# A change to a kernel

A Trainium2 kernel in Tile. Each change is traced through the code before it is run; then its result is given, and at the end why.

## The inputs

From the reference program:

~~~python
D_MODEL = 1024
BATCH = 1
SEQ = 1024
DEPTH = 1
GRID_W = 64
CTX_LEN = 256
EPS = 1e-6
SSD_HEADS = 16
SSD_HEAD_DIM = 64
SSD_INNER = SSD_HEADS * SSD_HEAD_DIM
SSD_GROUPS = 2
SSD_HPG = SSD_HEADS // SSD_GROUPS
SSD_STATE = 128
SSD_CONV = 3
SSD_CHUNK = 128
BC_WIDTH = SSD_GROUPS * SSD_STATE
XBC_WIDTH = SSD_INNER + 2 * BC_WIDTH
DA_HEADS = 4
DA_QK_DIM = 64
DA_V_DIM = 2 * DA_QK_DIM
DA_INNER = DA_HEADS * DA_V_DIM
Q_BLOCK = 128
ROPE_BASE = 10000.0
ROPE_AXIS_DIM = DA_QK_DIM // 2
MIX_WIDTH = SSD_INNER + DA_INNER
SPLITS = (SSD_INNER,
          SSD_INNER + XBC_WIDTH,
          SSD_INNER + XBC_WIDTH + 2 * SSD_HEADS,
          SSD_INNER + XBC_WIDTH + 2 * SSD_HEADS + DA_INNER,
          SSD_INNER + XBC_WIDTH + 2 * SSD_HEADS + 2 * DA_INNER)
IN_WIDTH = SPLITS[-1] + DA_INNER
D_FF = 2816
FFN_CONV = 3
kernel_name = 'hybrid_ssd_diffattn_dit_block'
F32 = jnp.float32
_first_inputs = setup_inputs
~~~

The reference program's inputs, by name, type and shape:

~~~text
x: float32 [1, 1024, 1024]
c: float32 [1, 1024]
ctx: float32 [1, 256, 1024]
c_ctx: float32 [1024]
w_mod: float32 [1, 1024, 6144]
b_mod: float32 [1, 6144]
norm1_g: float32 [1, 1024]
w_in: float32 [1, 1024, 4128]
conv_w: float32 [1, 3, 1536]
conv_b: float32 [1, 1536]
a_log: float32 [1, 2, 16]
dt_bias: float32 [1, 2, 16]
d_skip: float32 [1, 2, 16]
ssd_norm_g: float32 [1, 1024]
lam_q1: float32 [1, 64]
lam_k1: float32 [1, 64]
lam_q2: float32 [1, 64]
lam_k2: float32 [1, 64]
subln_g: float32 [1, 128]
w_out: float32 [1, 1536, 1024]
norm2_g: float32 [1, 1024]
w_up: float32 [1, 1024, 5632]
ffn_conv_w: float32 [1, 3, 2816]
ffn_conv_b: float32 [1, 2816]
w_down: float32 [1, 2816, 1024]
final_g: float32 [1024]
~~~

## The kernel

This version passes the check below. Parts that the changes do not touch are left out, as marked.

~~~python
import math
from contextlib import ExitStack
import numpy as np
import concourse.bass as bass
import concourse.tile as tile
from concourse import mybir
F32 = mybir.dt.float32
F32R = mybir.dt.float32r
AF = mybir.ActivationFunctionType
ALU = mybir.AluOpType
AX = mybir.AxisListType
PSUM = bass.MemoryType.PSUM
DRAM = bass.MemoryType.DRAM
P = 128
D = 1024
KT = D // P
SEQ = 1024
CTX = 256
TOK = SEQ + CTX
NT = TOK // P
CT = CTX // P
NL = SEQ // P
NH = 16
HD = 64
INNER = 1024
NG = 2
NS = 128
DA_H = 4
QK = 64
VD = 128
FF = 2816
NJ = FF // P
EPS = 1e-6
LAM_INIT = 0.8 - 0.6 * math.exp(-0.3 * 0)
GRID_W = 64
A_FILL = 0.9
ENG_B = "ppppdp"
ENG_R = "pdppdp"
LAG = 1
O_LO = "vvvv"
DG_ACT = (0, 1)
V_FIRST = 0
WM_AHEAD = 4
DEC_ACT = ()
TOK_LAG = 2
PP_BUFS = 2
VPS = 4
M_RATE = 1, 1, 1
WM_BUFS = 4
N_PRE = 4
LATE0 = 4
LATE_N = 8
F32_FROM = 2
WT_ENG = "aad"
AHEAD = 1
G_BUFS = 3
HB_BUFS = 2
Z_BUFS = 2
T_BUFS = 2
S_COST = 3.4
M_COST = 1.2
G_LONG = 3.3
G_A = 1.1
G_B = 2.3
N_EARLY = 2
E_B22 = "gvvv"
E_S1 = "vvvv"
E_T1 = "vvvv"
E_S3 = "vgvv"
E_S2 = "vvvv"
E_T2 = "vvvv"
E_T3 = "vvvv"
E_S4 = "gvvv"
E_T4 = "vgvv"
# ... lines 75 to 81 stand in the diff
D_LO = dict(B11="v", B12="v", B21="v", B22="v", T1="v", T2="v", T3="v", T4="v")
D_W = "ggggggg"
D_S = "gggg"
U_BUFS = 2
Y_STEP0 = 3
B_FILL = 1.1
U_X, U_B, U_C, U_Z, U_Q, U_K = 0, 8, 10, 12, 20, 24
def r32(ap):
    return ap.bitcast(F32)
class Prog:
    def __init__(self, tc, io, dbg=None):
        self.tc, self.nc, self.io, self.dbg = tc, tc.nc, io, dbg or {}
        self.pin = False
    def pool(self, es, name, bufs=1, side="left", space=None):
        kw = dict(name=name, bufs=bufs, reuse_waits="tile")
        if space is not None:
            kw["space"] = space
        if space is None:
            kw["side"] = side
        if space is DRAM:
            kw.pop("reuse_waits")
        return es.enter_context(self.tc.tile_pool(**kw))
    def stat_pool(self, es, name, bufs):
        p = self.pool(es, name, bufs, space=PSUM)
        return lambda n: p.tile([P, 512], F32, tag="st", name=n)
    def split(self, hi, lo, src, lo_eng=None):
        nc = self.nc
        nc.scalar.copy(hi, src)
        (lo_eng or nc.vector).tensor_tensor(out=lo, in0=src, in1=hi, op=ALU.subtract)
    def load_w(self, src, kt=KT, w=P, gain=None):
        nc, wp = self.nc, self.wp
        raw = wp.tile([P, kt, w], F32, tag="raw", bufs=self.w_raw, name="w_raw")
        hi = wp.tile([P, kt, w], F32R, tag="hi", bufs=self.w_split, name="w_hi")
        lo = wp.tile([P, kt, w], F32R, tag="lo", bufs=self.w_split, name="w_lo")
        nc.sync.dma_start(raw, src)
        if gain is not None:
            nc.gpsimd.tensor_tensor(out=raw, in0=raw, in1=gain.unsqueeze(2).broadcast_to([P, kt, w]), op=ALU.mult)
        self.split(hi, lo, raw, nc.gpsimd)
        return hi, lo
    def pe(self, ins):
        if self.pin:
            self.tc.keep_in_program_order(ins)
        return ins
    def mm(self, out, lhsT, rhs, start=True, stop=True):
        self.pe(self.nc.tensor.matmul(out, lhsT=lhsT, rhs=rhs, start=start, stop=stop))
    def mm3(self, out, lhs, rhs, first, last):
        self.mm(out, lhs[0], rhs[0], first, False)
        self.mm(out, lhs[1], rhs[0], False, False)
        self.mm(out, lhs[0], rhs[1], False, last)
    def dense(self, out, w, xhi, xlo, t0, n):
        kt = w[0].shape[1]
        for k in range(kt):
            self.mm3(out, (w[0][:, k, :], w[1][:, k, :]),
                     (xhi[:, k, t0:t0 + n], xlo[:, k, t0:t0 + n]), k == 0, k == kt - 1)
    def col_sums(self, sp, pp, src):
        *_, part = self.col_sum_steps(sp, pp, src, len(src))
        return part
    def col_sum_steps(self, sp, pp, src, n):
        nc = self.nc
        for i, s in enumerate(src):
            m = s.shape[-1]
            sq = sp.tile([P, 512], F32, name="sq", bufs=self.sq_bufs)
            nc.scalar.activation(sq[:, :m], s, AF.Square)
            yield
            if i == 0:
                ps = pp("cs_ps")
            j = i % 4
            self.pe(nc.tensor.matmul(ps[32 * j:32 * j + 32, :m], lhsT=self.ones[:, :32], rhs=sq[:, :m], start=i < 4,
                                     stop=i >= n - 4, tile_position=(0, 32 * j)))
        part = sp.tile([P, 512], F32, name="part", bufs=1)
        nc.scalar.copy(part[:, :m], ps[:, :m])
        yield part[:, :m]
    def col_rstd(self, sp, pp, part, n_feat, s0=None):
        nc = self.nc
        nb = part.shape[-1] // P
        ps = pp("cr_ps")
        rhs = self.inv32[:, 0:2] if s0 is None else self.gsel
        w = 2 if s0 is None else 4
        for b in range(nb):
            self.mm(ps[:, b * w:b * w + w], part[:, b * P:(b + 1) * P], rhs)
# ... lines 162 to 182 left out
        ps = pp("bc_ps")
        ps = ps[:, :nb * P]
        self.mm(ps, self.ones, dg[:, :nb, :].rearrange("p b t -> p (b t)"))
        return ps
    def rstd_steps(self, sp, pp, src, n, n_feat, out=None):
        for part in self.col_sum_steps(sp, pp, src, n):
            yield
        rs = self.col_rstd(sp, pp, part, n_feat)
# ... lines 191 to 200 left out
    def token_rstd(self, sp, pp, src, n_feat):
        *_, out = self.rstd_steps(sp, pp, src, len(src), n_feat)
        return out
    def build(self):
        with ExitStack() as es:
# ... lines 206 to 223 left out
            def ssd_rest():
                self.rest = True
                for _ in sd:
# ... lines 227 to 230 left out
    def run(self, at, filler, fill, drain):
        debt = 0.0
        for tile_no, gap in at:
            debt += fill * gap
            while debt > 0:
                cost = next(filler, None)
# ... lines 237 to 241 left out
    def consts(self, es):
# ... lines 243 to 248 left out
        def ld(name, shape, src=None, eng=None):
            t = cp.tile(shape, F32, name="c_" + name)
            (eng or nc.gpsimd).dma_start(t, io[name] if src is None else src)
# ... lines 252 to 255 left out
        self.masks = ld("masks", [P, 3, P], eng=nc.scalar)
# ... lines 257 to 271 left out
        self.gf = ld("gf", [P, KT])
# ... lines 273 to 319 left out
    def late_loads(self):
# ... lines 321 to 330 left out
        for i, n in enumerate(("lq1", "lk1", "lq2", "lk2")):
            nc.sync.dma_start(lamv[:, i, :], io[n].broadcast_to([P, QK]))
    def startup(self, es):
# ... lines 334 to 350 left out
        def load_x(t):
            for k in range(0, KT, 4):
                sl = (slice(None), slice(k, k + 4), slice(t * 512, (t + 1) * 512))
                nc.sync.dma_start(xl[sl], io["xT"][sl])
        parts = ((1, xc, hc, 0, CTX), (0, xl, hl, 0, 512), (0, xl, hl, 512, 512))
        srcs = [[x[:, k, t0:t0 + n] for k in range(KT)] for v, x, h, t0, n in parts]
        load_x(0)
        pms = []
        def mod_mm(g, k0, k1):
            if k0 == 0:
                pms.append(pp.tile([P, 256], F32, tag="m", name="pm"))
# ... lines 362 to 370 left out
        def mod(g):
# ... lines 372 to 376 left out
            for v in range(2):
# ... lines 378 to 383 left out
                ks = slice(4 * g, 4 * g + 4)
                nc.vector.scalar_tensor_tensor(out=self.amod[:, v, ks], in0=self.modc[:, v, 8 + 4 * g:12 + 4 * g],
                                               scalar=1.0, in1=self.g1[:, ks], op0=ALU.add, op1=ALU.mult)
        def scaled(i, rs):
            for k, xs in enumerate(srcs[i]):
                (nc.gpsimd if k % 3 == 2 else nc.vector).tensor_tensor(out=xs, in0=xs, in1=rs, op=ALU.mult)
        def modulated(g, i):
            v, x, (hi, lo), t0, n = parts[i]
            for k in range(4 * g, 4 * g + 4):
# ... lines 393 to 395 left out
                self.split(hi[:, k, t0:t0 + n], lo[:, k, t0:t0 + n], xa, nc.gpsimd if k % 2 else nc.vector)
# ... lines 397 to 434 left out
    def load_v(self, half):
        nc = self.nc
        raw = self.vwp.tile([P, KT, 272], F32, name="vraw", bufs=1)
        w = [self.vwp.tile([P, KT, 272], F32R, name=f"vw{i}", bufs=2) for i in range(2)]
        nc.sync.dma_start(raw, self.io["wV"][half])
        for k in range(0, KT, 4):
            self.split(w[0][:, k:k + 4, :], w[1][:, k:k + 4, :], raw[:, k:k + 4, :], nc.gpsimd)
        self.vws.append(w)
# ... lines 443 to 470 left out
    def inproj(self, es, e_wp):
# ... lines 472 to 474 left out
        with ExitStack() as e, ExitStack() as e_mp:
            mod_i = iter(range(32))
            def mods(n):
                for _, c in zip(range(n), mod_i):
# ... lines 479 to 491 left out
            with ExitStack() as e2:
# ... lines 493 to 495 left out
                for n, (half, i) in enumerate(order):
                    if n == 2 * n_early:
                        for _ in self.late:
# ... lines 499 to 510 left out
                    if LATE0 <= n < 2 * n_early:
                        for _ in range(LATE_N):
                            next(self.late, None)
# ... lines 514 to 517 left out
                    else:
                        self.split(*vst, pv[:, :256])
                    nc.vector.tensor_copy(dtt[:, half, i, :], pv[:, 256:272])
                    for s, v in enumerate(vst):
# ... lines 522 to 530 left out
            with ExitStack() as e2:
# ... lines 532 to 534 left out
                for pair in range(2):
                    for u0, ctx, dst in ((U_K, True, self.kd), (U_Q, False, self.qd)):
                        (ca, la), (cb, lb) = unit(u0 + 2 * pair, ctx), unit(u0 + 2 * pair + 1, ctx)
                        def put(ab, r, t0, n):
                            hi = rp.tile([P, 512], F32R, name="rhi", bufs=3)
                            lo = rp.tile([P, 512], F32R, name="rlo", bufs=3)
                            if ctx:
                                self.split(hi[:, :n], lo[:, :n], r)
# ... lines 543 to 546 left out
                            for s, t in ((0, hi), (1, lo)):
                                nc.sync.dma_start(r32(dst[pair, :, s, ab, :, t0:t0 + n]), r32(t[:, :n]))
# ... lines 549 to 552 left out
                        for t in range(2):
                            sl = slice(t * 512, (t + 1) * 512)
# ... lines 555 to 562 left out
                        if pair == 0 and ctx:
                            self.dt_prep(pp)
                        else:
                            for _ in range(4):
                                self.decay_prep(gp, *next(prep))
            for a in prep:
                self.decay_prep(gp, *a)
            with ExitStack() as e2:
# ... lines 571 to 585 left out
                for u in range(12):
# ... lines 587 to 591 left out
                    if ctx:
                        late.append((u, y))
# ... lines 594 to 663 left out
    def zproj(self, es):
        nc = self.nc
        zp = self.pool(es, "zp", 2, side="right")
        for u in range(KT):
            w = self.load_w(self.io["wU"][U_Z + u])
            for t in range(2):
                p = self.pm.tile([P, 512], F32, tag="mm", name="pz")
                sl = slice(t * 512, (t + 1) * 512)
# ... lines 672 to 681 left out
    def attention(self, es):
# ... lines 683 to 685 left out
        def load_head(h):
            pair, hh = divmod(h, 2)
            S, K = [], []
            for c in range(2):
                hc = 2 * hh + c
                s = ap.tile([P, SEQ], F32R, name="S")
                nc.sync.dma_start(r32(s), r32(self.qd[pair, hc].rearrange("a b r t -> (a b r) t")))
                k2 = []
                for part in range(2):
                    kt = ap.tile([P, TOK], F32R, name=f"K{part}")
                    for dup in range(2):
                        nc.sync.dma_start(r32(kt[dup * 64:(dup + 1) * 64, :]),
                                          r32(self.kd[pair, hc, part].rearrange("b r t -> (b r) t")))
                    k2.append(kt)
                S.append(s), K.append(k2)
            v = []
            for s in range(1 if h >= F32_FROM else 2):
                vt = ap.tile([P, NT, VD], F32R, name=f"V{s}")
                nc.sync.dma_start(r32(vt), r32(self.vd[h, s]))
                v.append(vt)
            return S, K, v
        def scores(n, c, st):
            h, qt = divmod(n, NL)
            S, K, _ = heads[h]
# ... lines 710 to 714 left out
            acc = self.s0[:, qt, h:h + 1] if c == 0 else st[:, 4:5]
            nc.vector.tensor_reduce(out=st[:, c:c + 1], in_=sc, axis=AX.X, op=ALU.max, negate=True)
            nc.scalar.activation(et, sc, AF.Exp, bias=st[:, c:c + 1], accum_out=acc)
# ... lines 718 to 725 left out
        def transpose(n, w, wt, gi):
# ... lines 727 to 735 left out
            else:
                self.split(hi, lo, tr[:, :m, :])
# ... lines 738 to 752 left out
        wt, done, prev = None, None, None
        for n in range(n_all + 2):
# ... lines 755 to 761 left out
            if done is not None:
                values(*done)
                done = None
# ... lines 765 to 773 left out
            if prev is not None:
                if m % 2 == 0:
                    wt = [[ap.tile([P, 4, 256], F32R, name=f"wt{s}", bufs=4) for s in range(2)] for _ in range(3)]
# ... lines 777 to 780 left out
                if m % 2 == 1:
                    done = (m, wt)
                yield n, G_A if long else G_B
            prev = (n, st, [e0, e1]) if n < n_all else None
    def ssd(self, es):
# ... lines 786 to 801 left out
        def state(d, i, prev, xw, bt):
# ... lines 803 to 805 left out
            for g in range(NG):
                sl = slice(g * 512, (g + 1) * 512)
# ... lines 808 to 831 left out
        def main(c, g):
            i, cs, ks = c + CT, slice(c * P, (c + 1) * P), slice(4 * g, 4 * g + 4)
# ... lines 834 to 848 left out
            def go():
                xg = slice(g * 512, (g + 1) * 512)
# ... lines 851 to 862 left out
                for d, st in ((0, self.Hf), (1, hb)):
# ... lines 864 to 871 left out
                    ts.append(t)
# ... lines 873 to 883 left out
                late.append((yg, zc, ks, cs, e[5]))
                yield M_COST * 0.85
                if len(late) > LAG:
                    yield from finish()
            return go
        def finish():
            yg, zc, ks, cs, e = late.pop(0)
            pt = self.pm.tile([P, 4, P], F32, tag="mm", name="yt")
            for q in range(4):
                self.pe(nc.tensor.transpose(pt[:, q, :], yg[:, q * P:(q + 1) * P], self.ident))
            if e is nc.gpsimd:
                y = sp.tile([P, 4, P], F32, name="yt")
                nc.scalar.copy(y, pt)
            else:
                y = pt
            e.tensor_tensor(out=zc, in0=y, in1=zc, op=ALU.mult)
            nc.sync.dma_start(self.yd[ks, :, cs].rearrange("k p t -> p k t"), zc)
            yield M_COST * 0.43
# ... lines 902 to 904 left out
        for c in range(NL):
            units += [(main, (c, 0)), (main, (c, 1))]
            if c < NL - 1:
                units.append((fwd, (c + CT, c)))
        ready = []
        for n in range(len(units) + AHEAD):
            if n < len(units):
# ... lines 912 to 914 left out
                ready.append(f(*a))
            if n >= AHEAD:
                yield from ready.pop(0)()
        while late:
            yield from finish()
    def mixffn(self, es, ssd_rest, e_pm):
        nc, io = self.nc, self.io
        sls = [slice(t * 512, (t + 1) * 512) for t in range(2)]
        e_o, e_p2, e_x1, e_mx, e_ysl, e_ysr, e_ffn, e_ep, e_tp1 = (ExitStack() for _ in range(9))
# ... lines 924 to 935 left out
        for t in range(2):
            yo = [yop.tile([P, DA_H, 512], F32R, name=f"yo{i}") for i in range(2)]
            rc = self.col_rstd(op, p2, self.col_sums(op, p2, os[t]), VD, self.s0[:, 4 * t:4 * t + 4, :])
            for h, o in enumerate(os[t]):
# ... lines 940 to 942 left out
                self.split(yo[0][:, h, :], yo[1][:, h, :], o, nc.gpsimd if O_LO[h] == "g" else None)
            yos.append(yo)
# ... lines 945 to 958 left out
        def step(gen, n=1):
            r = None
            for _ in range(n):
                r = next(gen, r)
            return r
# ... lines 964 to 968 left out
        for dt in range(KT):
            wa = self.load_w(io["wO"][dt][:, 8:12, :], kt=4)
            nc.sync.dma_start(x1[:, dt, :], io["xT"][:, dt, :])
            for t in range(2):
# ... lines 973 to 976 left out
                if 2 * dt + t >= Y_STEP0:
                    y0 = step(yp) or y0
        *_, y0 = [y0] + list(yp)
# ... lines 980 to 983 left out
        st = bank = lambda name: pu.tile([P, 512], F32, tag="b", name=name)
        tpool = [self.pool(es, "tp0", 4)]
        wp = self.pool(es, "wu")
        def operand(t):
            return [tpool[t].tile([P, 4, 512], F32R, tag="T", name=f"T{i}") for i in range(2)]
        def raw_w(src):
            raw = wp.tile([P, KT, P], F32, name="wraw", bufs=4)
            raw = raw[:, :src.shape[1], :]
            nc.sync.dma_start(raw, src)
            return raw
        def parts(src, lo_eng=None):
            kt = src.shape[1]
            hi, lo = (wp.tile([P, 4, P], F32R, name=n, bufs=3)[:, :kt, :] for n in ("whi", "wlo"))
            self.split(hi, lo, src, lo_eng or nc.gpsimd)
            return hi, lo
        def product(out, w, T, first, last):
            kt = w[0].shape[1]
            for k in range(kt):
                self.mm3(out, (w[0][:, k, :], w[1][:, k, :]), (T[0][:, k, :], T[1][:, k, :]),
                         first and k == 0, last and k == kt - 1)
        yp = y_prep(1, self.pool(e_ysl, "ysl"), st)
        def mix(t, ysr, each, half=lambda: None):
            ys, rs = ysr
            for dt in range(KT):
                raw = raw_w(io["wO"][dt][:, 0:8, :])
                p = bank("pb")
                for c in range(2):
                    ks = slice(4 * c, 4 * c + 4)
                    product(p, parts(raw[:, ks, :]), [y[:, ks, :] for y in ys], c == 0, c == 1)
# ... lines 1013 to 1024 left out
        def split_t(T, k, src, eng):
            self.split(T[0][:, k, :], T[1][:, k, :], src, eng)
# ... lines 1027 to 1029 left out
        got = {}
        def each0(dt):
            step(n2[0])
        def half0():
            got["y"] = step(yp) or got.get("y")
        def each1(dt):
            step(n2[1])
            if dt > 2:
                return
            rs = step(n2[0])
            if dt == 2:
                for T, k0 in ((B11, 0), (B21, 4)):
                    for k in range(4):
                        norm2(0, k0 + k, rs)
                        split_t(T, k, x1[:, k0 + k, sls[0]], nc.gpsimd if k % 2 else nc.vector)
        mix(0, y0, each0, half0)
        B11, B21 = operand(0), operand(0)
        mix(1, got["y"], each1)
        class Unit:
            def __init__(u, i0, n=2):
                u.i0, u.A, u.early = i0, [], False
                u.load(n)
            def load(u, n):
                u.A += [raw_w(io["wUp"][u.i0 + len(u.A) + i]) for i in range(n)]
            def sub(u, i, half):
                return u.A[i][:, 4 * half:4 * half + 4, :]
# ... lines 1056 to 1059 left out
            def mul(u, src, T, eng=None):
                ps = bank("pu")
                product(ps, parts(src, eng), T, True, True)
                return ps
            def p1(u, keep=False):
                ps = u.mul(u.sub(0, 0), B11)
                u.X = ep.tile([P, 512], F32, name="X1", bufs=N_EARLY) if keep else wp.tile([P, 512], F32, name="X", bufs=2)
                nc.scalar.copy(u.X, ps)
            def p2(u, keep=False):
                u.P2 = u.mul(u.sub(0, 1), B21)
# ... lines 1070 to 1076 left out
            def p356(u, which):
                we = lambda i: {"v": nc.vector, "g": nc.gpsimd}[E_W[i]] if u in first else None
                if which == 3:
                    u.S1 = u.sums(u.sub(1, 0), u.sub(1, 1), ALU.add)
                    u.S2 = u.sums(u.S1, u.sub(0, 0), ALU.subtract)
                    u.P3 = u.mul(u.sums(u.sub(0, 1), u.S2, ALU.subtract), B22, we(0))
# ... lines 1083 to 1117 left out
        step(n2[1])
        first[0].p2()
        step(n2[1])
        first[1].p1()
        rs = step(n2[1])
# ... lines 1123 to 1125 left out
        for u in early:
            u.p1(True)
            u.p2(True)
            u.A = []
# ... lines 1130 to 1133 left out
        tpool.append(self.pool(e_tp1, "tp1", 10))
        T1, T2, T3, B22, T4 = (operand(1) for _ in range(5))
        b11, b12, b21, b22 = ([x1[:, k0 + k, sls[t]] for k in range(4)] for k0, t in ((0, 0), (0, 1), (4, 0), (4, 1)))
        def sub(out, a, b, e):
            eng[e].tensor_tensor(out=out, in0=a, in1=b, op=ALU.subtract)
        eng = {"v": nc.vector, "g": nc.gpsimd}
        for k in range(4):
            norm2(1, 4 + k, rs)
            split_t(B22, k, b22[k], eng[E_B22[k]])
        for u in first:
            u.p356(3)
        for k in range(4):
            norm2(1, k, rs)
            sub(b11[k], b12[k], b11[k], E_S1[k])
            split_t(T1, k, b11[k], eng[E_T1[k]])
        for u in first:
            u.p356(5)
        for k in range(4):
            sub(b12[k], b22[k], b12[k], E_S3[k])
            sub(b22[k], b22[k], b11[k], E_S2[k])
            split_t(T2, k, b22[k], eng[E_T2[k]])
        for u in first:
            u.p356(6)
        for k in range(4):
            split_t(T3, k, b12[k], eng[E_T3[k]])
            sub(b21[k], b21[k], b22[k], E_S4[k])
            split_t(T4, k, b21[k], eng[E_T4[k]])
# ... lines 1161 to 1163 left out
        for j in range(0, NJ, 2):
            gate, val = first if j == 0 else (early + [Unit(i0) for i0 in (NJ + 2, 2)[N_EARLY:]]) if j == 2 else (Unit(NJ + j), Unit(j))
            for u in (gate, val):
                u.load(2 - len(u.A))
# ... lines 1168 to 1184 left out
        self.down(es, tpool, wp, bank, raw_w, parts, product)
    def gated(self, gp, p, b11, b12, b21, b22):
        nc = self.nc
        T = gp.tile([P, 4, 512], F32, tag="gt", name="T")
        for i, (a, b) in enumerate(((b12, b11), (b22, T[:, 0, :]), (b22, b12), (b21, T[:, 1, :]))):
            {"v": nc.vector, "g": nc.gpsimd}[U_T[i]].tensor_tensor(out=T[:, i, :], in0=a, in1=b, op=ALU.subtract)
        for i, b in enumerate((b11, b12, b21, b22)):
            if i != 1 or p >= NJ // 2 - D_BLOCKS[-1]:
                nc.sync.dma_start(self.gf_d[p, i], b)
        nc.sync.dma_start(self.gf_d[p, 4:8].rearrange("t p f -> p t f"), T)
    def down(self, es, tpool, wp, bank, raw_w, parts, product):
        nc, io = self.nc, self.io
        sls = [slice(t * 512, (t + 1) * 512) for t in range(2)]
        cuts = slice(0, 256), slice(256, 512)
        eng = {"v": nc.vector, "g": nc.gpsimd}
        xp = self.pool(es, "xp", 8, side="right")
        td = self.pool(es, "td", 14)
        class Tmp:
            def tile(_, shape, dt, name, bufs=None):
                if shape[-1] < P:
                    return small.tile(shape, dt, name=name, bufs=2)
                return wp.tile(shape, dt, tag="S", name=name, bufs=S_BUFS)
        small = self.pool(es, "sml")
        fp = Tmp()
        x = [[None] * 4 for t in range(2)]
        def load_x(u):
            for t in range(2):
                x[t][u] = xp.tile([P, 2, 512], F32, name="xf")
                nc.sync.dma_start(x[t][u], self.x1d[2 * u:2 * u + 2].rearrange("k p t -> p k t")[:, :, sls[t]])
        class Block:
            def __init__(u, k0, n):
                u.k0, u.n, u.raw, u.T = k0, n, {}, {}
            def stage(u, name):
                r = u.raw[name] = tpool[0].tile([P, 4, 512], F32, tag="T", name="stg")[:, :u.n, :]
                o = ("B11", "B12", "B21", "B22", "T1", "T2", "T3", "T4").index(name)
                p = u.k0 // 2
                nc.sync.dma_start(r, self.gf_d[p:p + u.n, o].rearrange("k p f -> p k f"))
            def make(u, name):
                T = u.T[name] = [td.tile([P, 3, 512], F32R, tag="T", name=f"T{i}")[:, :u.n, :] for i in range(2)]
                r = u.raw.pop(name)
                for i in range(0, u.n, D_CH):
                    c = slice(i, min(i + D_CH, u.n))
                    self.split(T[0][:, c, :], T[1][:, c, :], r[:, c, :], eng[D_LO[name]])
        def sums(in0, in1, op, e):
            n = in0.shape[1]
            t = wp.tile([P, 4, P], F32, tag="S", name="S", bufs=S_BUFS)[:, :n, :]
            eng[e].tensor_tensor(out=t, in0=in0, in1=in1, op=op)
            return t
        def acc(dt, t, ps, c=slice(0, 512)):
            o = x[t][dt // 2][:, dt % 2, c]
            nc.vector.scalar_tensor_tensor(out=o, in0=ps, scalar=self.gate5[:, dt:dt + 1], in1=o, op0=ALU.mult, op1=ALU.add)
        def weights(blk, u):
            return [raw_w(io["wD"][2 * u + i][:, blk.k0:blk.k0 + 2 * blk.n, :]) for i in range(2)]
        def unit(blk, u, A):
            a11, a12, a21, a22 = (A[i][:, h::2, :] for i in range(2) for h in range(2))
            T, d0, d1 = blk.T, 2 * u, 2 * u + 1
            def mul(w, e, name):
                ps = bank("pd")
                product(ps, parts(w, eng[e]), T[name], True, True)
                return ps
            p = mul(a11, D_W[0], "B11")
            X = wp.tile([P, 512], F32, name="X", bufs=2)
            nc.scalar.copy(X, p)
            acc(d0, 0, p)
            yield
            acc(d0, 0, mul(a12, D_W[1], "B21"))
            s1 = sums(a21, a22, ALU.add, D_S[0])
            yield
            p = mul(s1, D_W[2], "T1")
            acc(d0, 1, p)
            acc(d1, 1, p)
            s2 = sums(s1, a11, ALU.subtract, D_S[1])
            yield
            p = mul(s2, D_W[3], "T2")
            u2 = add("U2", p, X)
            acc(d0, 1, u2)
            s4 = sums(a12, s2, ALU.subtract, D_S[2])
            yield
            acc(d0, 1, mul(s4, D_W[4], "B22"))
            s3 = sums(a11, a21, ALU.subtract, D_S[3])
            yield
            u3 = add("U3", mul(s3, D_W[5], "T3"), u2)
            acc(d1, 1, u3)
            acc(d1, 0, u3)
            yield
            acc(d1, 0, mul(a22, D_W[6], "T4"))
            yield
        def add(name, ps, sb):
            o = small.tile([P, 512], F32, name=name)
            nc.vector.tensor_tensor(out=o, in0=ps, in1=sb, op=ALU.add)
            return o
# ... lines 1276 to 1298 stand in the diff
            k0 += 2 * n
        stages = [(b, n) for b in blocks for n in ORDER] + [(blocks[-1], "B12")]
        makes = list(stages)
        def make():
            b, n = makes.pop(0)
            b.make(n)
            if stages:
                b, n = stages.pop(0)
                b.stage(n)
        for _ in range(4):
            b, n = stages.pop(0)
            b.stage(n)
            if not stages or len(makes) - len(stages) == 1:
                A = weights(blocks[0], 0)
                load_x(0)
        for _ in range(7 - D_LAG):
            make()
        due = []
# ... lines 1317 to 1371 stand in the diff
    k = w.shape[0] // P
    return w.reshape(k, P, w.shape[1])[:, :, cols].transpose(1, 0, 2)
def _rope_tables():
    inv = np.power(np.float32(10000.0), -np.arange(0, 32, 2, dtype=np.float32) / np.float32(32)).astype(np.float32)
    row = np.repeat(np.arange(SEQ // GRID_W), GRID_W).astype(np.float32)
    col = np.tile(np.arange(GRID_W), SEQ // GRID_W).astype(np.float32)
    ang = np.concatenate([(row[:, None] * inv).T, (col[:, None] * inv).T])
    ang = np.tile(ang, (4, 1))
    return np.ascontiguousarray(np.stack([np.cos(ang), np.sin(ang)], axis=1).astype(np.float32))
def layouts(i):
    g = lambda n: np.asarray(i[n])
    w_in = g("w_in")[0]
    cols = []
    for base, n in ((1024, 8), (2048, 2), (2304, 2), (0, 8)):
        for u in range(n):
            cols.append(base + u * P + np.arange(P))
    for base in (2592, 3104):
        for pair in range(2):
            for half in range(2):
                c = [base + (2 * pair + hh) * 128 + m * 64 + ax * 32 + half * 16 + np.arange(16)
                     for hh in range(2) for m in range(2) for ax in range(2)]
                cols.append(np.concatenate(c))
    a = {}
    a["wU"] = np.stack([_units(w_in, c) for c in cols])
    a["wV"] = np.stack([_units(w_in, np.concatenate([3616 + 256 * h + np.arange(256), 2560 + 16 * h + np.arange(16)]))
                        for h in range(2)])
    w_mod = g("w_mod")[0]
    a["wmA"] = w_mod[:, :2048].reshape(KT, P, 2, 2, 512).transpose(3, 0, 1, 2, 4).reshape(2, KT, P, D)
    a["wmB"] = w_mod[:, 2048:].T.reshape(32, P, D)
    w_out = g("w_out")[0]
    a["wO"] = np.stack([_units(w_out, d * P + np.arange(P)) for d in range(KT)])
    w_up = g("w_up")[0]
    a["wUp"] = np.stack([_units(w_up, d * P + np.arange(P)) for d in range(2 * NJ)])
    w_down = g("w_down")[0]
    a["wD"] = np.stack([_units(w_down, d * P + np.arange(P)) for d in range(KT)])
    a["xT"] = g("x")[0].T.reshape(KT, P, SEQ).transpose(1, 0, 2)
    a["ctxT"] = g("ctx")[0].T.reshape(KT, P, CTX).transpose(1, 0, 2)
    a["c_col"] = _col(g("c")[0], KT)
    a["cctx_col"] = _col(g("c_ctx"), KT)
    a["c_row"] = g("c")
    a["bmod"] = _col(g("b_mod")[0], 48)
    a["g1"], a["g2"], a["gf"] = _col(g("norm1_g")[0], KT), _col(g("norm2_g")[0], KT), _col(g("final_g"), KT)
    a["gs"] = _col(g("ssd_norm_g")[0], KT)
    a["subg"] = _col(g("subln_g")[0], 1)
    a["convw"] = g("conv_w")[0].reshape(3, 12, P).transpose(2, 0, 1)
    a["convb"] = _col(g("conv_b")[0], 12)
    a["fcw"] = g("ffn_conv_w")[0].reshape(3, NJ, P).transpose(2, 0, 1)
    a["fcb"] = _col(g("ffn_conv_b")[0], NJ)
    a["alog"] = g("a_log")[0].reshape(1, 32)
    a["dtb"] = g("dt_bias")[0].reshape(1, 32)
    a["dskp"] = g("d_skip")[0][None]
    for n, s in (("lq1", "lam_q1"), ("lk1", "lam_k1"), ("lq2", "lam_q2"), ("lk2", "lam_k2")):
        a[n] = g(s)
    s = np.arange(P)
    a["masks"] = np.stack([np.eye(P), s[:, None] <= s[None, :], s[:, None] >= s[None, :]], axis=1).astype(np.float32)
    a["rope"] = _rope_tables()
    return {k: np.ascontiguousarray(v) for k, v in a.items()}
def kernel(**inputs):
    import concourse.bacc as bacc
    from concourse.bass_utils import run_bass_kernel_spmd
    arrays = layouts(inputs)
    nc = bacc.Bacc("TRN2", target_bir_lowering=False, num_devices=1)
    io = {n: nc.dram_tensor(n, a.shape, mybir.dt.from_np(a.dtype), kind="ExternalInput").ap() for n, a in arrays.items()}
    io["outT"] = nc.dram_tensor("outT", (KT, P, SEQ), F32, kind="ExternalOutput").ap()
    with tile.TileContext(nc, schedule_with_timeline_sim=True) as tc:
        Prog(tc, io).build()
    r = run_bass_kernel_spmd(nc, [arrays], core_ids=[0])
    out = np.asarray(r.results[0]["outT"]).reshape(D, SEQ)
    return np.ascontiguousarray(out.T).reshape(1, SEQ, D)
~~~

## The check

Each version is built for the chip and then run in the instruction-level simulator with its race detector on. The run must end, and the outputs must be finite and agree with the reference within bounds. A version can fail by a data race, a semaphore race, a deadlock, NaN or inf, wrong values, a read of memory that it has not written, or a refusal by the build. The simulator fills memory that was never written with NaN and refuses most reads of bytes that still belong to an earlier tile. Tile gives a tile its slot at its first write; tiles of one tag take their slots in the order in which the code first writes them, while other ready work may be reordered; a deadlock over slots is found when the kernel is built.

## Change 1, to the kernel above

~~~diff
--- before.py
+++ after.py
@@ -75,7 +75,10 @@
 E_W = "ggv"
 FIRST_GAP = 12.0
 S_BUFS = 6
-D_BLOCKS = 3, 3, 3, 2
+D_BLOCKS = 3, 3, 2, 3
+D_PLAIN = 3
+D_WP = "gv"
+FIN = "vvvvvvvv", "aaaaaaaa", "vvvvvvvv"
 D_LAG = 2
 D_CH = 1
 U_T = "vvvv"
@@ -1276,23 +1279,30 @@
         ORDER = "B11", "B21", "T1", "T2", "B22", "T3", "T4"
         xs = [], [], []
         rsd = [self.rstd_steps(fp, bank, iter(v), KT, D, o) for v, o in zip(xs, (None, None, False))]
-        got = [None] * 3
-        def step(i, n=1):
-            for _ in range(n):
-                got[i] = next(rsd[i], got[i])
-        def finish(i):
-            t, c = ((0, slice(0, 512)), (1, cuts[0]), (1, cuts[1]))[i]
+        got, done = [None] * 3, [0] * 3
+        part = [(0, slice(0, 512)), (1, cuts[0]), (1, cuts[1])]
+        def step(j):
+            if done[j] < min(len(xs[j]), KT) or len(xs[j]) == KT and done[j] < KT + 3:
+                got[j] = next(rsd[j], got[j])
+                done[j] += 1
+                if done[j] == KT + 3:
+                    finish(j)
+        def finish(j):
+            t, c = part[j]
             for k in range(KT):
                 o = x[t][k // 2][:, k % 2, c]
-                if i == 1:
+                if FIN[j][k] == "a":
                     nc.scalar.mul(o, o, self.gf[:, k:k + 1])
-                    nc.gpsimd.tensor_tensor(out=o, in0=o, in1=got[i], op=ALU.mult)
+                    nc.gpsimd.tensor_tensor(out=o, in0=o, in1=got[j], op=ALU.mult)
                 else:
-                    nc.vector.scalar_tensor_tensor(out=o, in0=o, scalar=self.gf[:, k:k + 1], in1=got[i],
+                    nc.vector.scalar_tensor_tensor(out=o, in0=o, scalar=self.gf[:, k:k + 1], in1=got[j],
                                                    op0=ALU.mult, op1=ALU.mult)
                 if k % 2:
                     dst = io["outT"][k - 1:k + 1].rearrange("k p t -> p k t")
                     nc.sync.dma_start(dst[:, :, sls[t]][:, :, c], x[t][k // 2][:, :, c])
+        def ready(dt, j):
+            t, c = part[j]
+            xs[j].append(x[t][dt // 2][:, dt % 2, c])
         blocks, k0 = [], 0
         for n in D_BLOCKS:
             blocks.append(Block(k0, n))
@@ -1317,55 +1327,41 @@
         seq = [(b, u) for b in range(len(blocks)) for u in range(4)]
         for n, (b, u) in enumerate(seq):
             blk, final = blocks[b], b == len(blocks) - 1
-            if final and u == 3:
+            if final and u == 4 - D_PLAIN:
                 break
             nxt = weights(blocks[seq[n + 1][0]], seq[n + 1][1]) if n + 1 < len(seq) else None
             if b == 0 and u < 3:
                 load_x(u + 1)
             for i, _ in enumerate(unit(blk, u, A)):
-                if b == 0 and u == 0 and i < D_LAG:
+                if (b == 0 and u == 0 and i < D_LAG or u == 3 and i >= D_LAG or b and u == 0 and i < D_LAG or
+                        final and u == 3 - D_PLAIN and i == 2 + D_LAG):
                     make()
-                if u == 3 and i >= D_LAG or b and u == 0 and i < D_LAG or final and u == 2 and i == 2 + D_LAG:
-                    make()
-                if final and u and i in (2, 4):
+                if final and u and i in (1, 2, 4, 5):
                     for j in range(3):
                         step(j)
             if final:
-                for k in (2 * u, 2 * u + 1):
-                    for t, c, v in ((0, slice(0, 512), xs[0]), (1, cuts[0], xs[1]), (1, cuts[1], xs[2])):
-                        v.append(x[t][u][:, k % 2, c])
+                for j in range(3):
+                    ready(2 * u, j), ready(2 * u + 1, j)
             A = nxt
-        T = blk.T
-        w = [parts(a, eng[D_W[0]]) for a in A]
-        pair = lambda name, c: [t[:, :, c] for t in T[name]]
-        full = slice(0, 512)
-        def plain(i, t, c, between=lambda: None):
-            ps = bank("pd")[:, c]
-            for h, names in enumerate((("B11", "B12"), ("B21", "B22"))):
-                product(ps, [v[:, h::2, :] for v in w[i]], pair(names[t], c), h == 0, h == 1)
-                between()
-            acc(6 + i, t, ps, c)
-        xq = lambda i, t, c: x[t][3][:, i, c]
-        plain(0, 0, full, lambda: [step(j) for j in range(3)])
-        xs[0].append(xq(0, 0, full))
-        plain(1, 0, full)
-        step(0)
-        xs[0].append(xq(1, 0, full))
-        plain(0, 1, full, lambda: step(0))
-        for v, c in zip(xs[1:], cuts):
-            v.append(xq(0, 1, c))
-        step(1), step(2)
-        plain(1, 1, cuts[0], lambda: step(0))
-        step(0)
-        finish(0)
-        xs[1].append(xq(1, 1, cuts[0]))
-        step(1)
-        plain(1, 1, cuts[1], lambda: step(1))
-        step(1)
-        finish(1)
-        xs[2].append(xq(1, 1, cuts[1]))
-        step(2, 5)
-        finish(2)
+        raws = A + [a for v in range(u + 1, 4) for a in weights(blk, v)]
+        ws = {}
+        for j, (t, c) in enumerate(part):
+            for i, raw in enumerate(raws):
+                dt = 2 * u + i
+                ps = bank("pd")[:, c]
+                if j == 0:
+                    w = [td.tile([P, 2 * blk.n, P], F32R, tag="T", name=f"T{i}") for i in range(2)]
+                    self.split(*w, raw, eng[D_WP[i % 2]])
+                    ws[i] = w
+                for h, names in enumerate((("B11", "B12"), ("B21", "B22"))):
+                    product(ps, [v[:, h::2, :] for v in ws[i]], [v[:, :, c] for v in blk.T[names[t]]], h == 0, h == 1)
+                    for q in range(j + 1):
+                        step(q)
+                acc(dt, t, ps, c)
+                ready(dt, j)
+        while done[0] < KT + 3 or done[1] < KT + 3 or done[2] < KT + 3:
+            for j in range(3):
+                step(j)
 def _col(a, n):
     return np.ascontiguousarray(np.asarray(a).reshape(n, P).T)
 def _units(w, cols):
~~~

### Trace

1. Hunks in order.
   - Constants: `D_BLOCKS` goes from 3,3,3,2 to 3,3,2,3. `D_PLAIN = 3`, `D_WP` and `FIN` are new.
   - `step`/`finish`/`ready`: bookkeeping over `xs`, `got`, `done`. `finish` picks its engines through `FIN` and stores to `outT`.
   - Unit loop: the break moves from u == 3 to u == 1 of the last block, the two `make()` conditions are merged, and the condition for `step` now names i in (1, 2, 4, 5).
   - Tail: the hand-written `plain` calls become a loop over `part` (j) and six raws (i). Weight splits now go to pool `td`, tag "T", instead of `parts` (tags "whi"/"wlo" in `wp`). PSUM tiles come from `bank("pd")`.

2. Block bounds. Does the reordered `D_BLOCKS` match what `gated` stored? `NJ // 2` is 11. The sum 3+3+2+3 is 11, and `k0 += 2 * n` gives k0 = 0, 6, 12, 16. The last block reads p = 8..10 of index 1 ("B12"). `if i != 1 or p >= NJ // 2 - D_BLOCKS[-1]` stores index 1 for p >= 8, so every B12 slice staged was written. Closed by that line.

3. Count of `make()`. `makes` has 4*7 + 1 = 29 entries. `for _ in range(7 - D_LAG)` takes 5. Block 0, u=0, i=0,1 takes 2. `unit` yields seven times (i = 0..6), so each of the three u == 3 units that run takes 5 (i = 2..6). The next block's u=0 takes 2. That is 7 + 3*7 = 28. The last is `final and u == 3 - D_PLAIN and i == 2 + D_LAG`, that is u=0, i=4: B12. Total 29. The last block's u=3 is not reached because of the break at u=1. No condition holds twice at one i, so merging the two `if`s loses no call.

4. Slots of `td` while units run. `td = self.pool(es, "td", 14)`, tag "T". A block makes 7 names times 2 (hi, lo) = 14 tiles, the full pool. At a middle transition, u=3, i=2: B11, B21 and T1 have had their last product, so 6 slots are free or about to be, and the next B11 needs 2. In the last block at u=0, i=4, T1 and T2 have been read for the last time, so B12's two tiles find 4 slots. No cycle here.

5. What is still live in `td` when the tail starts? The tail reads `blk.T[names[t]]` with names ("B11","B12") and ("B21","B22"). For t=0 that is B11 and B21. For t=1 (j=1 and j=2) it is B12 and B22. All four pairs were written before the tail in code order: B12 at u=0, i=4, the others earlier. So 8 tiles hold slots through j=0. T1, T2, T3 and T4 are dead after unit u=0. Slots left for others: 14 - 8 = 6.

6. What does the tail ask from that tag? `raws = A + [...]` holds A (u=1, two tiles) plus weights for v=2 and v=3 (four tiles): six raws. For j == 0 each i runs `w = [td.tile([P, 2 * blk.n, P], F32R, tag="T", ...) for i in range(2)]`, so two tiles per i and 12 in total. A tile of [128, 6, 128] takes 3072 B against 6144 B for a [P,3,512] tile, so it fits one slot, but slots are counted per tile: two half-sized tiles do not share one. The comprehension's `i` has its own scope, so `D_WP[i % 2]` and `ws[i]` use the outer i.

7. When are the weight tiles released? `ws[i] = w` and `for v in ws[i]` is read for j=0, j=1 and j=2. The last read of ws[0] is at j=2, i=0, after all of j=0 in the code.
   - i=0: live 8 + 2 = 10.
   - i=1: 12.
   - i=2: 14, full.
   - i=3: the hi tile's first write (`nc.scalar.copy(hi, src)` in `split`) needs a fifteenth slot.

8. Can a slot come free before i=3's split? The candidates are three.
   - B11/B21: last read at j=0, i=5, which needs ws[5] and is thus behind ws[3] in the tag's first-write order.
   - B12/B22: last read at j=2, i=5, which also needs ws[5].
   - ws[0..2]: last reads at j=2, i=0..2.

9. Could the scheduler pull j=2, i=0 forward past j=0, i=3? Its output is a `bank("pd")` tile of tag "b". Tiles of one tag are first written in code order, so the tile of j=0, i=3 must be first written before that of j=1, i=0, and j=2 comes after both. The first write of the j=0, i=3 bank is a product that reads ws[3]. So ws[3] waits for a release by j=2, i=0, whose bank waits for the bank of j=0, i=3, which waits for ws[3]. This cycle holds for any number of PSUM banks in `pu`, whose pool line is left out.

10. Does step 5 overcount? It would if B12 were not live at j=0. But B12's `make` precedes every tail weight of the same tag in code order, and its reads come only with t=1. Likewise B22 is read at t=1. The count of 8 stands: 8 + 12 = 20 tiles against 14.

11. `raw_w` has 4 "wraw" buffers and six raws are requested in a row before the first split. The fifth DMA waits for the split of the first raw, which finds slots by step 7, so this alone does not close a cycle.

12. `step` and `finish`. `done[j] < min(len(xs[j]), KT)` keeps the generator from pulling an absent item of `iter(v)`. `finish(j)` follows when `done` reaches KT + 3. Part of `rstd_steps` is left out, so that step count cannot be checked here. For "a", `nc.scalar.mul` takes a per-partition SBUF scale, and GpSimd multiplies SBUF by `got[1]`. The passing code used the same two instructions for i == 1 with `got[1]`, where `rsd[1]` was also built with `None`. `got[2]` may lie in PSUM, but `FIN[2]` is all "v".

13. Weighing. The index, make-count and DRAM checks hold. The slot cycle of steps 7 to 9 is independent of timing: the fourth weight pair of the tail can get no slot until instructions that depend on it have run. It is expected to be found while the kernel is built, before any value is computed. The forecast is a deadlock over the slots of `td` tag "T".

Verdict before the run: it deadlocks (chance of passing: 3 in 100).

### Result

The version deadlocked.

~~~text
DeadlockException: Deadlock detected!
Tile T0_14024 (needed by I-14026, InstTensorCopy from kernel.py::112) is waiting for a slot of tag 'T' of pool 'td' (bufs=14); all of that tag's slots are held by T0_13677, T0_13703, T0_13774, T0_13890, T0_13940, T0_13970, T0_13997, T1_13678, T1_13704, T1_13775, T1_13891, T1_13941, T1_13971, T1_13998.
If the tiles on a line above must be live at the same time, raise bufs= for their tag or give some of them another tag.
  line 1432, in kernel: with tile.TileContext(nc, schedule_with_timeline_sim=True) as tc:
~~~

## Trying a fix

Steps 5 to 9 found this fault: the waiting T0_14024 is the fourth weight pair's hi tile, and the 14 named holders are eight block tiles plus three pairs. Six slots must hold six pairs, so each pair needs one full-size tile.

~~~diff
--- before.py
+++ after.py
@@ -1351,5 +1351,6 @@
                 ps = bank("pd")[:, c]
                 if j == 0:
-                    w = [td.tile([P, 2 * blk.n, P], F32R, tag="T", name=f"T{i}") for i in range(2)]
+                    wt = td.tile([P, 2, 2 * blk.n, P], F32R, tag="T", name="Tw")
+                    w = [wt[:, s, :, :] for s in range(2)]
                     self.split(*w, raw, eng[D_WP[i % 2]])
                     ws[i] = w
~~~

Eight block tiles plus six weight tiles make exactly 14. Each weight tile takes 2 * 6 * 128 * 4 = 6144 B, the size of a [P, 3, 512] tile, so the pool does not grow. T1 to T4 are last read in unit u=0 and free the six slots. The remaining risk is a second fault in the PSUM banks or the left-out steps of rstd_steps, which the build never reached; it looks small. Chance of passing: 88 in 100.

The patched version passed the check.

The run confirms that 8 + 6 = 14 slots suffice and that neither the PSUM banks nor the steps of `rstd_steps` hid a second fault; the patched version was not run on a chip. The patch cures the fault for the check and gives up no part of the change, only separate slots for hi and lo. By count, `D_PLAIN = 1` would also fit, at 8 + 4 tiles, but drops plain units.

## Why change 1 failed

The rule that decides the case is Tile's: a live tile holds one slot of its tag whatever its size, and tiles of one tag are first written in code order. The full tag that the message lists bears it out.

Before the change the tail had two raws. It split them by `parts`, into tags "whi" and "wlo" of `wp` with three buffers each, so the kept weights asked nothing of `td`.

On a chip. The build stops while the instructions are being ordered, so no program exists and nothing reaches a chip.

The trace in hindsight. Steps 7 to 9 decided it: 8, 10, 12, 14 live, the fourth pair stuck, and the PSUM tag order barring an early j = 2. Step 12 left the `KT + 3` count of `rstd_steps` open, resting on left-out lines; the patched version keeps that code and passes, which settles it for the check. Step 11's six raws in 4 "wraw" slots are harmless, as it argued: the patched version still asks for six and passes. Step 9 rightly needed no count of PSUM banks. Step 6 noted that a weight tile takes 3072 B of a 6144 B slot, which is the room that the patch uses.

To carry over. When a change keeps tiles alive across several passes in a tag that already holds others, add the earlier tiles still to be read to all the kept ones and compare with bufs, one slot per tile whatever its size. Then check whether the first release lies behind the waiting write, through the order of another tag too.
